# A change to a kernel

A Trainium2 kernel in raw Bass. Each change is traced through the code before it is run; then its result is given, and at the end why.

## The inputs

From the reference program:

~~~python
D_MODEL = 1024
BATCH = 1
SEQ = 512
DEPTH = 2
N_MIXERS = 2
RMS_EPS = 1e-6
ROPE_THETA = 10000.0
NEG_INF = -1e30
N_NSA_LAYERS = (DEPTH + 1) // 2
N_MLA_LAYERS = DEPTH // 2
NSA_HEADS = 16
NSA_HEAD_DIM = D_MODEL // NSA_HEADS
NSA_KV_GROUPS = 4
NSA_HEADS_PER_GROUP = NSA_HEADS // NSA_KV_GROUPS
CMP_LEN = 32
CMP_STRIDE = 16
CMP_CHUNKS = CMP_LEN // CMP_STRIDE
CMP_HIDDEN = 128
SEL_LEN = 64
SEL_RATIO = SEL_LEN // CMP_STRIDE
SEL_TOPK = 16
SEL_FORCE = 1e4
WINDOW = 512
NSA_Q_BLOCK = 64
NSA_Q_DIM = NSA_HEADS * NSA_HEAD_DIM
NSA_KV_DIM = NSA_KV_GROUPS * NSA_HEAD_DIM
NSA_IN_DIM = NSA_Q_DIM + 6 * NSA_KV_DIM + 3 * NSA_HEADS
MLA_HEADS = 8
MLA_NOPE_DIM = 128
MLA_ROPE_DIM = 64
MLA_V_DIM = 128
MLA_Q_LORA = 256
MLA_KV_LORA = 256
MLA_IN_DIM = MLA_Q_LORA + MLA_KV_LORA + MLA_ROPE_DIM
ATTN_Q_BLOCK = 128
MOE_GROUPS = 8
MOE_EXPERTS_PER_GROUP = 8
MOE_EXPERTS = MOE_GROUPS * MOE_EXPERTS_PER_GROUP
MOE_TOP_K = 2
MOE_FF = 256
MOE_BLOCK = 128
~~~

The reference program's inputs, by name, type and shape:

~~~text
x: float32 [1, 512, 1024]
norm_mix: float32 [2, 1024]
norm_ffn: float32 [2, 1024]
nsa_w_in: float32 [1, 1024, 2608]
nsa_cmp_pos: float32 [1, 2, 32, 64]
nsa_cmp_w1: float32 [1, 2, 2048, 128]
nsa_cmp_w2: float32 [1, 2, 128, 64]
nsa_q_norm: float32 [1, 64]
nsa_k_norm: float32 [1, 3, 64]
nsa_w_out: float32 [1, 1024, 1024]
mla_w_in: float32 [1, 1024, 576]
mla_q_lat_norm: float32 [1, 256]
mla_kv_lat_norm: float32 [1, 256]
mla_w_uq: float32 [1, 256, 1536]
mla_w_ukv: float32 [1, 256, 2048]
mla_q_nope_norm: float32 [1, 128]
mla_q_rope_norm: float32 [1, 64]
mla_k_nope_norm: float32 [1, 128]
mla_k_rope_norm: float32 [1, 64]
mla_w_out: float32 [1, 1024, 1024]
moe_w_group: float32 [2, 1024, 8]
moe_b_group: float32 [2, 8]
moe_w_expert: float32 [2, 1024, 64]
moe_b_expert: float32 [2, 64]
moe_w_gate: float32 [2, 64, 1024, 256]
moe_w_up: float32 [2, 64, 1024, 256]
moe_w_down: float32 [2, 64, 256, 1024]
~~~

## The kernel

This version passes the check below. Parts that the changes do not touch are left out, as marked.

~~~python
from contextlib import ExitStack
import numpy as np
import concourse.bass as bass
from concourse import mybir
F32 = mybir.dt.float32
I32 = mybir.dt.int32
BF16 = mybir.dt.bfloat16
U32 = mybir.dt.uint32
ALU = mybir.AluOpType
ACT = mybir.ActivationFunctionType
AX = mybir.AxisListType.X
P = 128
D = 1024
S = 512
TILES = S // P
KD = D // P
# ... lines 17 to 21 left out
EXPERTS = GROUPS * PER_GROUP
ROUTER = GROUPS + EXPERTS
TOPK = 2
FF = 256
ROWS = S * TOPK
CHUNKS = ROWS // P
BLOCK = 64
SLOTS = 4
# ... lines 30 to 33 left out
DH = 64
# ... lines 35 to 37 left out
CMP_SLOTS = 32
# ... lines 39 to 48 left out
NOPE = 128
ROPE = 64
QK = NOPE + ROPE
VDIM = 128
LORA = 256
# ... lines 54 to 58 left out
MLA_SCALE = QK ** -0.5
class Chain:
    def __init__(self, engine, semaphore):
        self.engine, self.semaphore, self.count, self.turn = engine, semaphore, 0, None
# ... lines 63 to 70 left out
        self.turn, self.each, self.before = turn, each, self.count
    def leave(self, turns):
        assert self.count - self.before == self.each, (self.count - self.before, self.each)
        self.turn = None
        self.count = self.before + turns * self.each
    def mark(self, instruction):
        self.count = self.count + 1
        instruction.then_inc(self.semaphore, 1)
    def join(self):
        self.engine.wait_ge(self.semaphore, self.value())
def build(nc, a, out, stages):
    with ExitStack() as ctx:
        def sb(name, shape, dt=F32):
            return ctx.enter_context(nc.sbuf_tensor("sb_" + name, shape, dt))
        def sem(name):
            return ctx.enter_context(nc.semaphore(name))
        ps = ctx.enter_context(nc.psum_tensor("ps", [P, 8, 512], F32))
# ... lines 88 to 93 left out
        ident = sb("ident", [P, P])
        minus_half = sb("minus_half", [P, 1])
        ring = sb("ring", [P, SLOTS, 3, KD * FF])
        xsT = sb("xsT", [P, KD, ROWS + BLOCK])
# ... lines 98 to 101 left out
        y_sb = sb("y_sb", [P, 2, 512])
# ... lines 103 to 126 left out
        pos = sb("pos", [P, TOPK, TILES])
        pos_u = sb("pos_u", [P, TOPK * TILES], U32)
        wt = sb("wt", [P, TOPK, TILES])
        count = sb("count", [P, 6, EXPERTS])
# ... lines 131 to 140 left out
        def xs_in(c):
            rows = hT[:, :, :].rearrange("p k n -> p (k n)") if c < CHUNKS // 2 else h[:, :, :].rearrange("p t n -> p (t n)")
            return rows[:, c % (CHUNKS // 2) * D:(c % (CHUNKS // 2) + 1) * D]
# ... lines 144 to 146 left out
        sorted_space = xsT[:, :, :].rearrange("p k n -> p (k n)")
        low_hot = sorted_space[:, 0:8 * P].rearrange("p (c n) -> p c n", c=TOPK * TILES)
        high_hot = sorted_space[:, 8 * P:8 * P + 64].rearrange("p (c n) -> p c n", c=TOPK * TILES)
        pos_low = sb("pos_low", [P, TOPK * TILES], U32)
        pos_high = sb("pos_high", [P, TOPK * TILES], U32)
        col_no = sb("col_no", [P, P])
# ... lines 153 to 160 stand in the diff
        scratch = xsT[:, :, :].rearrange("p k n -> p (k n)")
        h_space = h[:, :, :].rearrange("p t n -> p (t n)")
        hT_space = hT[:, :, :].rearrange("p k n -> p (k n)")
        tri = sb("tri", [P, P])
        turn = sb("turn", [P, 2, TILES, ROPE])
        def cut(space, at, *shape):
            size = int(np.prod(shape))
            v = space[:, at:at + size]
            if len(shape) == 2:
                v = v.rearrange("p (a b) -> p a b", a=shape[0])
            if len(shape) == 3:
                v = v.rearrange("p (a b c) -> p a b c", a=shape[0], b=shape[1])
            return v, at + size
        mla_gain = sb("mla_gain", [P, 2 * LORA + 2 * QK])
        mean_sq = sb("mean_sq", [P, 3, TILES])
        w_uq, at = cut(work, 0, 2, HEADS * QK)
        w_ukv, at = cut(work, at, 2, HEADS * KV_HEAD)
        m_probs, end = cut(work, 0, 4, 2, S)
        m_probsT, end = cut(work, end, 2, 2, S)
        assert end <= at
        qnT, at = cut(work, at, HEADS, S)
        knT, at = cut(work, at, HEADS, S)
        qrT, at = cut(work, at, MLA_PAIRS, S)
        krT, at = cut(work, at, S)
        assert at <= (SLOTS - 1) * 3 * KD * FF
        v_mla, _ = cut(h_space, 0, TILES, D)
        mla_w_out, _ = cut(scratch, 0, KD, D)
        cT, at = cut(scratch, 0, 4, S)
        c_rows, at = cut(scratch, at, 2, MLA_IN)
        kr_one, at = cut(scratch, at, TILES, ROPE)
# ... lines 191 to 204 stand in the diff
        w_in, _ = cut(slot0, 0, KD, MLA_IN)
        half_space = block_flat
        w_kv, _ = cut(slot0, 0, KD, KV_GROUPS * 2 * DH)
        w_odd, at = cut(slot0, 0, KD, GROUP_IN)
        qn_T, at = cut(slot0, at, 2, 2, S)
        last_normed, at = cut(slot0, 0, NORMED)
        last_rotated, at = cut(slot0, at, 4, P)
        last_first, at = cut(slot0, at, NORMED)
        last_second, at = cut(slot0, at, NORMED)
        assert at <= KD * GROUP_IN
        w_even, at = cut(scratch, 0, KD, GROUP_IN)
        cmp_w1, at = cut(scratch, at, CMP_LEN, CMP_HIDDEN)
        nsa_w_out, _ = cut(scratch, 0, KD, D)
        cmp_mask, at = cut(scratch, at, 2, TILES, CMP_SLOTS)
        k_blocks, at = cut(scratch, at, KV_GROUPS, 2 * CMP_SLOTS)
        qk_T, at = cut(work, 0, KV_GROUPS, 4, S)
        v_all, at = cut(work, at, TILES, KV_GROUPS, 2 * DH)
        cmp_PT, at = cut(work, at, KV_GROUPS, S)
        n_probs, early = cut(work, at, 4, 2, S)
        n_probsT, late = cut(work, early, 2, 2, S)
        kc_T, at = cut(work, at, KV_GROUPS + 1, S)
        normed, at = cut(work, at, 2, NORMED)
        rotated, at = cut(work, at, 4, P)
        assert at <= early
        rope_first, at = cut(work, early, NORMED)
        rope_second, at = cut(work, at, NORMED)
        nsa_gain, at = cut(work, at, SHARE + 3, DH)
        cmp_w2, at = cut(work, at, 2, DH)
        w_gates, at = cut(work, at, KD, GATES)
        assert at <= late
        cos_t, at = cut(h_space, 0, TILES, SHARE + 2, DH)
        sin_t, at = cut(h_space, at, TILES, SHARE + 2, DH)
        row_sq, at = cut(h_space, at, NORMED)
        gates, at = cut(h_space, at, TILES, GATES)
        cmp_probs, at = cut(half_space, 0, TILES * SHARE, CMP_SLOTS)
        gates_T, _ = cut(half_space, 0, S)
        cmp_p4 = cmp_probs.rearrange("p (t r) n -> p t r n", t=TILES)
        hidden, at = cut(half_space, at, 2, KV_GROUPS * CMP_SLOTS)
        k_cmp, at = cut(half_space, at, 2, DH)
        v_blocks, at = cut(y_flat, 0, KV_GROUPS, 2, P)
# ... lines 245 to 288 left out
        n_scaled = sem("n_scaled")
        n_turned = sem("n_turned")
# ... lines 291 to 296 stand in the diff
        mla_up_loaded = sem("mla_up_loaded")
        out_loaded = sem("out_loaded")
# ... lines 299 to 317 left out
        x_ready = sem("x_ready")
# ... lines 319 to 336 left out
        pos_ready = sem("pos_ready")
# ... lines 338 to 343 left out
        weights_loaded = [sem(f"weights_loaded{i}") for i in range(SLOTS)]
        block_ready = sem("block_ready")
        up_done = sem("up_done")
        silu_done = sem("silu_done")
# ... lines 348 to 350 left out
        down_done = sem("down_done")
        y_ready = sem("y_ready")
        y_written = [sem(f"y_written{u}") for u in range(2)]
        y_seen = sem("y_seen")
        extra_sent = sem("extra_sent")
        extra_made = sem("extra_made")
        ex = [{n: sem(f"extra{l}_{n}") for n in
               ("loaded", "block", "up", "silu", "hid", "turned", "hidT", "down", "y", "written")}
# ... lines 359 to 361 left out
        OUT_PARTS = 2 * TILES
        UP_BANKS = (0, 3)
# ... lines 364 to 372 stand in the diff
            return 4 + 2 * (s % 2)
        def unit_bank(u):
# ... lines 375 to 392 left out
        def _(sp):
            for t in range(TILES):
                sp.dma_start(x[:, t, :], a["x"][t * P:(t + 1) * P, :]).then_inc(x_loaded[t], 16)
            def moe_loads(l):
                done = l * EXPERTS
                for u in range(SLOTS):
                    if l > 0 and u == 0:
                        sp.wait_ge(down_done, done)
# ... lines 401 to 409 left out
                with sp.Fori(1, EXPERTS // SLOTS) as i:
                    for u in range(SLOTS):
                        sp.wait_ge(down_done, (i - 1) * SLOTS + (done + u + 1))
                        expert_weights(sp, l, i * SLOTS + u, u).then_inc(weights_loaded[u], 16)
# ... lines 414 to 420 stand in the diff
                        sp.wait_ge(ex[l]["down"], q + 1)
                        expert_weights(sp, l, e, 0).then_inc(ex[l]["loaded"], 16)
                    sp.wait_ge(ex[l]["down"], n + 1)
                    sp.sem_inc(y_seen, 1)
            mixers = [0]
            def mla_loads():
                sp.wait_ge(down_done, EXPERTS - 3)
                sp.dma_start(w_in, a["mla_w_in"].rearrange("(p k) n -> p k n", k=KD)).then_inc(mla_in_loaded, 16)
                sp.wait_ge(down_done, EXPERTS - 2)
                sp.dma_start(w_uq, a["mla_w_uq"].rearrange("(c p) n -> p c n", p=P)).then_inc(mla_up_loaded, 16)
                sp.wait_ge(down_done, EXPERTS - 1)
# ... lines 432 to 435 left out
            def nsa_loads():
# ... lines 437 to 444 left out
                sp.dma_start(w_odd, a["nsa_w_group"][1]).then_inc(odd_loaded, 16)
                sp.wait_ge(unit_done, TILES)
# ... lines 447 to 452 stand in the diff
                sp.dma_start(nsa_w_out, a["nsa_w_out"]).then_inc(out_loaded, 16)
            for ph in range(PHASES):
# ... lines 455 to 462 left out
            sp.wait_ge(x_ready, TILES * (len(stages)))
# ... lines 464 to 467 left out
        def _(pool):
# ... lines 469 to 480 left out
            step(pool.affine_select(out=ident[:, :], in_=ones[:, :], compare_op=ALU.is_equal, fill=0.0,
                                    base=0, pattern=[[-1, P]], channel_multiplier=1))
            step(pool.affine_select(out=below[:, :], in_=ones[:, :], compare_op=ALU.is_gt, fill=0.0,
                                    base=0, pattern=[[1, P]], channel_multiplier=-1))
# ... lines 485 to 504 left out
            pool.affine_select(out=tri[:, :], in_=tri[:, :], compare_op=ALU.is_ge, fill=NEG,
                               base=0, pattern=[[-1, P]], channel_multiplier=1).then_inc(consts_ready, 1)
# ... lines 507 to 510 left out
            def unit_scales(u):
                pool.wait_ge(u_summed, u + 1)
                step(pool.tensor_scalar(unit_ms[:, u % 2, :], unit_ms[:, u % 2, :], EPS, None, ALU.add))
                pool.tensor_tensor(unit_ms[:, u % 2, :], unit_ms[:, u % 2, :],
                                   minus_half[:, 0:1].to_broadcast([P, SHARE + 2]), ALU.pow).then_inc(u_scales, 1)
            def nsa_scales():
                for u in range(UNITS):
                    unit_scales(u)
                    if u == 0:
                        pool.dma_start(mla_gain[:, :], a["mla_gain"].partition_broadcast(P)).then_inc(small_loaded, 16)
                        pool.dma_start(mla_cols[:, :], a["mla_cols"]).then_inc(small_loaded, 16)
# ... lines 522 to 534 left out
            def moe_moves(l):
                pool.wait_ge(token_ready, l + 1)
                pool.wait_ge(rows_sent, 16 * TILES * (l + 1))
                for c in range(CHUNKS):
                    pool.indirect_dma_start(
                        out=xs_in(c), out_offset=None, in_=h_dram,
                        in_offset=bass.IndirectOffsetOnAxis(ap=token_of[:, c:c + 1], axis=0)).then_inc(rows_landed[c], 16)
                pool.wait_ge(tables_ready, l + 1)
                for j in range(2):
# ... lines 544 to 552 stand in the diff
                            out_offset=bass.IndirectOffsetOnAxis(ap=row_now[:, u:u + 1], axis=0),
# ... lines 554 to 568 stand in the diff
                    pool.wait_ge(ssq_ready, (n - 1) * TILES + t + 1)
                    step(pool.tensor_scalar(rstd[:, t:t + 1], ssq[:, t:t + 1], EPS, None, ALU.add))
                    pool.tensor_tensor(rstd[:, t:t + 1], rstd[:, t:t + 1], minus_half[:, 0:1], ALU.pow).then_inc(rstd_ready, 1)
# ... lines 572 to 584 left out
        def _(act):
            norms = [0]
            turns = [0]
# ... lines 588 to 591 left out
            def norm_squares(layer=None):
                n, m = norms[0], turns[0]
                norms[0] += 1
                def square(t):
                    if n == 0:
                        act.wait_ge(x_loaded[t], 16)
                    else:
                        act.wait_ge(x_ready, TILES * n - TILES + t + 1)
# ... lines 600 to 616 left out
            def moe_act(l):
# ... lines 618 to 622 left out
                base = l * EXPERTS
                def gate(done, u):
                    act.wait_ge(up_done, done + 1)
                    nc.scalar.activation(silu[:, :], ps[:, UP_BANKS[u], 0:P], ACT.Silu).then_inc(silu_done, 1)
                def turn_hidden(done):
                    act.wait_ge(hid_turned, done + 1)
                    nc.scalar.copy(hidT[:, :], ps[:, 1, 0:P]).then_inc(hidT_ready, 1)
# ... lines 630 to 637 left out
                turn_hidden(base)
                chunk_half(3)
                chunk_half(4)
                gate(base + 1, 1)
                chunk_half(5)
# ... lines 643 to 649 stand in the diff
                        turn_hidden(done)
                n = act.value_load(extra_n[0:1, l:l + 1], min_val=0, max_val=MAX_EXTRA)
# ... lines 652 to 658 stand in the diff
                        act.wait_ge(s["up"], q + 1)
                        nc.scalar.activation(silu[:, :], ps[:, 0, 0:P], ACT.Silu).then_inc(s["silu"], 1)
                        act.wait_ge(s["turned"], q + 1)
                        nc.scalar.copy(hidT[:, :], ps[:, 1, 0:P]).then_inc(s["hidT"], 1)
                        act.wait_ge(s["y"], q + 1)
                        for j in range(2):
                            act.dma_start(ys_dram[bass.ds(row, BLOCK), j * 512:(j + 1) * 512],
# ... lines 666 to 671 stand in the diff
                    act.wait_ge(c_done, t + 1)
                    if t >= 2:
                        act.wait_ge(c_turned, t - 1)
                    for j, (lo, hi) in enumerate(((0, LORA), (LORA, 2 * LORA), (2 * LORA, MLA_IN))):
                        bank = ps[:, 4 + 2 * (t % 2), lo:hi] if j < 2 else ps[:, 5 + 2 * (t % 2), 0:ROPE]
                        last = nc.scalar.activation(c_rows[:, t % 2, lo:hi], bank, ACT.Square, scale=(hi - lo) ** -0.5,
                                                    accum_out=mean_sq[:, j, t:t + 1])
                    last.then_inc(c_squares, 1)
                    if t >= 1:
                        act.wait_ge(c_turned, t)
                        nc.scalar.copy(cT[:, :, (t - 1) * P:t * P], ps[:, (t - 1) % 2, :].rearrange("p (c n) -> p c n", c=4)).then_inc(cT_ready, 1)
                def unit_rows(u):
# ... lines 684 to 693 left out
                    nc.scalar.activation(m_squares[:, 4 * NOPE:].rearrange("p (r d) -> p r d", r=2), q[:, :, NOPE:QK], ACT.Square,
                                         scale=ROPE ** -0.5).then_inc(u_squared, 1)
                    nc.scalar.copy(v_mla[:, t, 2 * pair * VDIM:(2 * pair + 2) * VDIM].rearrange("p (r d) -> p r d", r=2),
                                   kv[:, :, NOPE:KV_HEAD]).then_inc(v_taken, 1)
                def unit_columns(u):
# ... lines 699 to 701 left out
                    if u == 0:
                        act.wait_ge(mla_col_ready, 1)
# ... lines 704 to 706 left out
                    nc.scalar.copy(qrT[:, pair, cols], ps[:, 1, 0:P]).then_inc(qk_taken, 1)
# ... lines 708 to 710 left out
                nc.scalar.copy(cT[:, :, (t - 1) * P:t * P], ps[:, (t - 1) % 2, :].rearrange("p (c n) -> p c n", c=4)).then_inc(cT_ready, 1)
                for u in range(1, MLA_UNITS):
                    unit_rows(u)
                    if u == 3:
                        act.wait_ge(kr_turned, 1)
                        nc.scalar.copy(krT, ps[:, 1, :]).then_inc(krT_ready, 1)
# ... lines 717 to 729 left out
                for s in range(MLA_STEPS):
# ... lines 731 to 734 left out
                    nc.scalar.copy(m_probsT[:, s % 2, :, 0:n], ps[:, 2:4, 0:n]).then_inc(nT_ready, 1)
                    if s + 2 < MLA_STEPS:
                        exps(s + 2)
            def nsa_act():
                act.dma_start(gain[:, :], a["norm_mix"][0:1, :].partition_broadcast(P)).then_inc(first_gain, 16)
                norm_squares()
                for g in range(KV_GROUPS):
                    act.wait_ge(kv_done, g + 1)
                    nc.scalar.copy(kc_T[:, g, :], ps[:, 5 + g % 3, :]).then_inc(kv_taken, 1)
                act.wait_ge(gates_done, 1)
                nc.scalar.activation(gates_T[0:GATES, :], ps[0:GATES, 3, :], ACT.Exp, scale=-1.0).then_inc(gates_exp, 1)
                def unit_rows(u):
# ... lines 747 to 751 left out
                    nc.scalar.copy(v_all[:, t, g, :], ps[:, unit_bank(u), NORMED:GROUP_IN]).then_inc(v_taken, 1)
# ... lines 753 to 776 left out
                def spread_values():
                    act.wait_ge(cmp_products, 2)
                    for r in range(SHARE):
                        rows = slice(r * CMP_SLOTS, (r + 1) * CMP_SLOTS)
# ... lines 781 to 839 left out
        def _(pe):
# ... lines 841 to 854 left out
            def turn_tile(rows, n, t, after):
                pe.wait_ge(h_ready, n * TILES + t + 1)
                for half in range(2):
                    if t >= 2:
                        pe.wait_ge(hT_dve if half else hT_act, n * TILES + t - 1)
# ... lines 860 to 884 left out
            def turn_sums(l, n, t):
                pe.wait_ge(x_ready, TILES * 2 * l + t + 1)
                for half in range(2):
                    if t >= 2:
                        pe.wait_ge(hT_dve if half else hT_act, n * TILES + t - 1)
# ... lines 890 to 914 left out
            def moe_pe(l):
                pe.wait_ge(hots_ready, l + 1)
                for c in range(TOPK * TILES):
                    last = nc.tensor.matmul(ps[:, 0, 0:CHUNKS], low_hot[:, c, :], high_hot[:, c, :],
                                            start=(c == 0), stop=(c == TOPK * TILES - 1))
                last.then_inc(inverted, 1)
# ... lines 921 to 927 stand in the diff
                    pe.wait_ge(hid_done, n + (base + 1))
                    nc.tensor.transpose(ps[:, 1, 0:P], hid[:, :], ident[:, :]).then_inc(hid_turned, 1)
                def finish(n, u):
                    pe.wait_ge(hidT_ready, n + (base + 1))
                    expert_down(ring[:, u]).then_inc(down_done, 1)
                def down(n, u, turn):
                    turn_hidden(n)
                    finish(n, u)
# ... lines 936 to 953 left out
                up(1, 1, 0)
                turn_chunk(5)
                turn_chunk(6)
                turn_hidden(1)
# ... lines 958 to 971 stand in the diff
                pe.wait_ge(tables_ready, l + 1)
                n = pe.value_load(extra_n[0:1, l:l + 1], min_val=0, max_val=MAX_EXTRA)
                with pe.If(n > 0):
                    with pe.Fori(0, n) as q:
                        pe.wait_ge(s["block"], q + 1)
                        pe.wait_ge(s["loaded"], q * 16 + 16)
                        expert(ring[:, 0], x_block[:, 0], UP_BANKS[0]).then_inc(s["up"], 1)
# ... lines 979 to 986 stand in the diff
                mixers[0] += 1
                pe.wait_ge(out_loaded, 16 * (n + 1))
                turn = norms[0]
                norms[0] += 1
                def product(t, half, ks):
# ... lines 992 to 1013 left out
            def mla_pe():
# ... lines 1015 to 1058 left out
                def unit_columns(u):
# ... lines 1060 to 1069 left out
                    nc.tensor.transpose(ps[:, 1, 0:P], m_rotated[:, u % 2, :], ident[:, :]).then_inc(u_turned, 1)
# ... lines 1071 to 1088 left out
                def scores(s):
# ... lines 1090 to 1102 left out
                    for r in range(2):
                        rows = slice(r * ROPE, (r + 1) * ROPE)
# ... lines 1105 to 1144 left out
            def nsa_pe():
# ... lines 1146 to 1203 left out
                def pack():
# ... lines 1205 to 1207 left out
                    for m in range(CMP_LEN):
                        where = slice(m, m + CMP_STRIDE * (N_CMP - 1) + 1, CMP_STRIDE)
                        for a2 in range(2):
                            rows = slice(a2 * DH, (a2 + 1) * DH)
# ... lines 1212 to 1264 left out
                def scores(s):
# ... lines 1266 to 1275 left out
                    for r in range(2):
                        rows = slice(r * DH, (r + 1) * DH)
# ... lines 1278 to 1339 left out
        def _(dve):
            step = Chain(dve, dve_step)
            norms = [0]
            turns = [0]
# ... lines 1344 to 1368 left out
            def scale_router(l):
                dve.wait_ge(router_loaded, 48 * (l + 1))
                nc.vector.tensor_tensor(w_router[:, :, :], w_router[:, :, :],
                                        router_gain[:, :].unsqueeze(2).to_broadcast([P, KD, ROUTER]), ALU.mult
                                        ).then_inc(router_scaled, 1)
            def pick_tile(l, t):
# ... lines 1375 to 1383 left out
                first, second = e_best[:, t, 0:1], e_best[:, t, 1:2]
# ... lines 1385 to 1403 left out
                v.tensor_tensor(pick[:, 2, t, :], pick[:, 0, t, :], pick[:, 1, t, :], ALU.add).then_inc(picks_ready, 1)
            def route(l):
                v = nc.vector
                dve.wait_ge(counted, (l + 1) * TILES)
                total, upto, start, blocks, b_upto, b_from = (count[:, i] for i in range(6))
# ... lines 1409 to 1416 left out
                v.tensor_copy(pos_u[:, :], pos[:, :, :].rearrange("p k t -> p (k t)")).then_inc(pos_ready, 1)
                dve.wait_ge(pos_ready, l + 1)
# ... lines 1419 to 1431 left out
                v.engine_nop().then_inc(group_shift, 1)
# ... lines 1433 to 1459 left out
                step(v.tensor_reduce(extra_f[:, 0:1], row, AX, ALU.add))
                v.tensor_copy(extra_i[:, :], extra_f[:, 0:2]).then_inc(tables_ready, 1)
                dve.wait_ge(group_exp, 2 * (l + 1))
                step(v.tensor_reduce(w_work[:, 2], shares, AX, ALU.add))
# ... lines 1464 to 1469 stand in the diff
                def join_hidden(u):
# ... lines 1471 to 1478 stand in the diff
                def chunk_half(c):
                    dve.wait_ge(chunk_turned, l * CHUNKS + c + 1)
                    nc.vector.tensor_copy(xsT[:, 4:8, c * P:(c + 1) * P],
                                          ps[:, CHUNK_BANK + 2 * (c % 2) + 1, :].rearrange("p (k n) -> p k n", k=4)).then_inc(xsT_dve, 1)
                def first_block(n, chunks):
# ... lines 1484 to 1486 left out
                    nc.vector.tensor_copy(x_block[:, n % 2], xsT[:, :, bass.ds(r, BLOCK)]).then_inc(block_ready, 1)
                chunk_half(0)
                first_block(0, 1)
                dve.wait_ge(silu_done, base + 1)
# ... lines 1491 to 1495 left out
                dve.wait_ge(silu_done, base + 2)
                join_hidden(1)
                for c in range(5, CHUNKS):
                    chunk_half(c)
                first_block(2, CHUNKS)
                first_block(3, CHUNKS)
# ... lines 1502 to 1521 stand in the diff
                        dve.wait_ge(s["silu"], q + 1)
# ... lines 1523 to 1537 stand in the diff
                norm_no, turn_no = norms[0], turns[0]
                norms[0] += 1
                turns[0] += 1
                for t in range(TILES):
# ... lines 1542 to 1544 left out
                    for half in range(2):
                        part = 2 * t + half
                        dve.wait_ge(out_done, n * OUT_PARTS + part + 1)
                        nc.vector.tensor_tensor(x[:, t, half * 512:(half + 1) * 512], x[:, t, half * 512:(half + 1) * 512],
                                                ps[:, 4 + part % OUT_BANKS, :], ALU.add).then_inc(out_added, 1)
# ... lines 1550 to 1552 left out
                    nc.vector.engine_nop().then_inc(x_ready, 1)
                turned_half(turn_no, TILES - 1)
                scale(norm_no, TILES - 1)
                pick_tile(layer, TILES - 1)
# ... lines 1557 to 1578 stand in the diff
                    for j, (lo, hi) in enumerate(((0, LORA), (LORA, 2 * LORA))):
                        step.mark(v.scalar_tensor_tensor(out=c_rows[:, t % 2, lo:hi], in0=ps[:, 4 + 2 * (t % 2), lo:hi],
                                                         scalar=mean_sq[:, j, t:t + 1], in1=g_lat[:, lo:hi],
                                                         op0=ALU.mult, op1=ALU.mult))
                    step(v.scalar_tensor_tensor(out=kr_one[:, t, :], in0=ps[:, 5 + 2 * (t % 2), 0:ROPE],
                                                scalar=mean_sq[:, 2, t:t + 1], in1=g_kr, op0=ALU.mult, op1=ALU.mult))
                    v.engine_nop().then_inc(c_ready, 1)
                def rotate_key():
# ... lines 1587 to 1589 left out
                    v.tensor_tensor(kr_rows, rope_a.unsqueeze(2).to_broadcast([P, TILES, 2, ROPE]),
                                    rope_b.unsqueeze(2).to_broadcast([P, TILES, 2, ROPE]), ALU.add).then_inc(kr_staged, 1)
                def unit_sums(u):
# ... lines 1593 to 1596 left out
                    v.tensor_reduce(unit_ms[:, u % 2, 4:6], m_squares[:, 4 * NOPE:].rearrange("p (r d) -> p r d", r=2), AX,
                                    ALU.add).then_inc(u_summed, 1)
                def unit_norm(u):
# ... lines 1600 to 1602 left out
                    rows = m_normed[:, u % 2, :].rearrange("p (r d) -> p r d", r=4)
# ... lines 1604 to 1612 left out
                def unit_rotate(u):
# ... lines 1614 to 1618 left out
                    v.tensor_tensor(m_rotated[:, u % 2, :].rearrange("p (r d) -> p r d", r=2), m_first, m_second,
                                    ALU.add).then_inc(u_rotated, 1)
# ... lines 1621 to 1654 left out
            def nsa_dve():
# ... lines 1656 to 1659 left out
                v.engine_nop().then_inc(nsa_consts, 1)
# ... lines 1661 to 1667 left out
                half = DH // 2
                heads = SHARE + 2
                def spread(tables, lo, hi):
                    return tables[:, :, lo:hi].unsqueeze(2).to_broadcast([P, TILES, heads, hi - lo])
                def gains_of(lo, hi):
                    return nsa_gain[:, 0:heads, lo:hi].unsqueeze(1).to_broadcast([P, TILES, heads, hi - lo])
# ... lines 1674 to 1691 left out
                def unit_rotate(u):
# ... lines 1693 to 1695 left out
                    rows = unit_normed(u).rearrange("p (r d) -> p r d", d=DH)
                    first = raw_first.rearrange("p (r d) -> p r d", d=DH)
# ... lines 1698 to 1720 left out
                def place_keys():
                    dve.wait_ge(cmp_products, 3)
                    for r in range(2):
                        rows = slice(r * DH, (r + 1) * DH)
# ... lines 1725 to 1808 left out
def layout(inputs):
    arrays = {}
    for name, value in inputs.items():
# ... lines 1812 to 1819 left out
        elif name == "moe_w_gate":
            down = np.asarray(inputs["moe_w_down"])
# ... lines 1822 to 1881 left out
~~~

## The check

Each version is built for the chip and then run in the instruction-level simulator with its race detector on. The run must end, and the outputs must be finite and agree with the reference within bounds. A version can fail by a data race, a semaphore race, a deadlock, NaN or inf, wrong values, a read of memory that it has not written, or a refusal by the build. The simulator fills memory that was never written with NaN and refuses most reads of bytes that still belong to an earlier tile. The race detector takes semaphore waits and drains, with what follows from them, as order. Queue order serves between TensorE's matmuls and transposes, except in the row-tile case below; on another engine it does not order a compute instruction's write after an earlier compute instruction's read, whatever the distance. It also counts as data races, when nothing orders them, two engines on one PSUM bank and 32-partition quadrant, reads included; two matmuls from different row tiles of one tiling mode into one bank and quadrant; and two Pool instructions in which different Q7 cores both read or both write the same 16 partitions, the cores being counted from each operand's start partition. A wait on an engine's compute instruction covers its earlier compute instructions. Most reads of SBUF or PSUM bytes last written under another tensor's name are refused, padding included.

## Change 1, to the kernel above

~~~diff
--- before.py
+++ after.py
@@ -153,8 +153,10 @@
         chunk_no = sb("chunk_no", [P, CHUNKS])
         token_no = sb("token_no", [P, TOPK, TILES])
         token_of = sb("token_of", [P, CHUNKS], U32)
-        y_in = xsT[:, :, :].rearrange("p k n -> p (k n)")[:, 0:TOPK * TILES * D].rearrange(
-            "p (b n) -> p b n", b=TOPK * TILES)
+        kept_end = sb("kept_end", [P, 2])
+        kept_in = sb("kept_in", [P, 3, TOPK * TILES])
+        kept_slot = sb("kept_slot", [P, 2, TOPK * TILES])
+        sent_wt = sb("sent_wt", [P, TOPK * TILES])
         h_dram = nc.dram_tensor("token_rows", (S, D), F32, kind="Internal").ap()
         ys_dram = nc.dram_tensor("expert_rows", (ROWS, D), F32, kind="Internal").ap()
         work = ring[:, 1:SLOTS].rearrange("p s i n -> p (s i n)")
@@ -191,14 +193,17 @@
         kr_rows, at = cut(scratch, at, TILES, 2, ROPE)
         rope_a, at = cut(scratch, at, TILES, ROPE)
         rope_b, at = cut(scratch, at, TILES, ROPE)
+        m_cos, at = cut(scratch, at, TILES, 2, ROPE)
+        m_sin, at = cut(scratch, at, TILES, 2, ROPE)
+        hits, end = cut(scratch, at, TOPK * TILES, BLOCK)
+        shares_of, end = cut(scratch, end, 2, TILES, 2 * BLOCK)
+        shares_T, end = cut(scratch, end, 2, S)
         m_squares, at = cut(scratch, at, 4 * NOPE + 2 * ROPE)
         m_normed, at = cut(scratch, at, 2, 4 * NOPE)
         m_rope, at = cut(scratch, at, 2, ROPE)
         m_first, at = cut(scratch, at, 2, ROPE)
         m_second, at = cut(scratch, at, 2, ROPE)
         m_rotated, at = cut(scratch, at, 2, 2 * ROPE)
-        m_cos, at = cut(scratch, at, TILES, 2, ROPE)
-        m_sin, at = cut(scratch, at, TILES, 2, ROPE)
         mla_cols = sb("mla_cols", [P, 2])
         mla_col = sb("mla_col", [P, 1])
         slot0 = ring[:, 0].rearrange("p i n -> p (i n)")
@@ -291,6 +296,13 @@
         nT_ready = sem("nT_ready")
         n_weighed = sem("n_weighed")
         o_out = sem("o_out")
+        sent_ready = sem("sent_ready")
+        shares_made = sem("shares_made")
+        shares_turned = sem("shares_turned")
+        shares_ready = sem("shares_ready")
+        y_kept = sem("y_kept")
+        rows_filled = sem("rows_filled")
+        kept_done = sem("kept_done")
         mla_col_ready = sem("mla_col_ready")
         small_loaded = sem("small_loaded")
         mla_in_loaded = sem("mla_in_loaded")
@@ -364,9 +376,13 @@
         OUT_BANKS = 2
         CHUNK_BANK = 4
         FIRST = 2
+        SENT = EXPERTS - 2
+        SENT_PAIRS = SENT // 2
         FFN_ROWS = (1, 3)
         SMALL = 16 * 2
         NSA_SMALL = 16 * 6
+        def kept_bank(t):
+            return (4, 6, 0, 2)[t]
         def mla_bank(u):
             return 2 + 2 * (u % 3)
         def mla_score_bank(s):
@@ -414,7 +430,7 @@
                 sp.wait_ge(extra_made, 16 * 2 * (l + 1))
                 n = sp.value_load(extra_n[0:1, l:l + 1], min_val=0, max_val=MAX_EXTRA)
                 with sp.If(n > 0):
-                    sp.wait_ge(down_done, done + EXPERTS)
+                    sp.wait_ge(down_done, done + SENT)
                     sp.sem_inc(ex[l]["down"], 1)
                     with sp.Fori(0, n) as q:
                         e = sp.value_load(extra_t[0:1, l, 0, bass.ds(q, 1)], min_val=0, max_val=EXPERTS - 1)
@@ -447,6 +463,8 @@
                 sp.dma_start(w_even, a["nsa_w_group"][2]).then_inc(even_loaded, 16)
                 sp.wait_ge(unit_done, 2 * TILES)
                 sp.dma_start(w_odd, a["nsa_w_group"][3]).then_inc(odd_loaded, 16)
+                for part in range(ROWS // S):
+                    sp.dma_start(ys_dram[part * S:(part + 1) * S, :], a["x"]).then_inc(rows_filled, 16)
                 sp.wait_ge(unit_done, 3 * TILES)
                 sp.wait_ge(cmp_products, 1)
                 mixers[0] += 1
@@ -544,9 +562,11 @@
                     pool.dma_start(extra_t[0:1, l, j, :], extra_i[0:MAX_EXTRA, j:j + 1]).then_inc(extra_made, 16)
                 if l + 1 < LAYERS and 3 in stages:
                     load_router(l + 1)
-                with pool.Fori(0, EXPERTS // 2) as i:
+                if l == 0:
+                    pool.wait_ge(rows_filled, 16 * (ROWS // S))
+                with pool.Fori(0, SENT_PAIRS) as i:
                     for u in range(2):
-                        pool.wait_ge(y_ready, i * 2 + (l * EXPERTS + u + 1))
+                        pool.wait_ge(y_ready, i * 2 + (l * SENT + u + 1))
                         pool.sem_inc(y_seen, 1)
                         pool.indirect_dma_start(
                             out=ys_dram.rearrange("r (j n) -> (r j) n", j=2),
@@ -554,15 +574,16 @@
                             in_=y_sb[:, u, :], in_offset=None, bounds_check=2 * ROWS - 1, oob_is_err=False
                         ).then_inc(y_written[u], 16)
                 for u in range(2):
-                    pool.wait_ge(y_written[u], 8 * EXPERTS * (l + 1))
+                    pool.wait_ge(y_written[u], 16 * SENT_PAIRS * (l + 1))
                 pool.wait_ge(extra_sent, l + 1)
-                pool.wait_ge(pos_ready, l + 1)
+                pool.wait_ge(sent_ready, l + 1)
                 for t in range(TILES):
                     for k in range(TOPK):
                         c = k * TILES + t
                         pool.indirect_dma_start(
-                            out=y_in[:, c, :], out_offset=None, in_=ys_dram,
-                            in_offset=bass.IndirectOffsetOnAxis(ap=pos_u[:, c:c + 1], axis=0)
+                            out=xs_in(c), out_offset=None, in_=ys_dram,
+                            in_offset=bass.IndirectOffsetOnAxis(ap=pos_u[:, c:c + 1], axis=0),
+                            bounds_check=ROWS - 1, oob_is_err=False
                         ).then_inc(rows_landed[c], 16)
             def norm_scales(n):
                 for t in range(TILES):
@@ -643,7 +664,7 @@
                 chunk_half(6)
                 turn_hidden(base + 1)
                 chunk_half(7)
-                with act.Fori(1, EXPERTS // 2) as i:
+                with act.Fori(1, SENT_PAIRS) as i:
                     for u in range(2):
                         done = i * 2 + (base + u)
                         gate(done, u)
@@ -652,7 +673,7 @@
                 s = ex[l]
                 with act.If(n > 0):
                     for u in range(2):
-                        act.wait_ge(y_written[u], 8 * (base + EXPERTS))
+                        act.wait_ge(y_written[u], 16 * SENT_PAIRS * (l + 1))
                     act.wait_ge(extra_made, 16 * 2 * (l + 1))
                     with act.Fori(0, n) as q:
                         row = act.value_load(extra_t[0:1, l, 1, bass.ds(q, 1)], min_val=0, max_val=ROWS - BLOCK)
@@ -666,6 +687,12 @@
                                           y_sb[j * BLOCK:(j + 1) * BLOCK, 0, :]).then_inc(s["written"], 16)
                         act.wait_ge(s["written"], q * 32 + 32)
                 nc.scalar.nop().then_inc(extra_sent, 1)
+                gate(base + SENT, 0)
+                turn_hidden(base + SENT)
+                act.wait_ge(shares_turned, l + 1)
+                nc.scalar.copy(shares_T, ps[:, 4:6, :]).then_inc(shares_ready, 1)
+                gate(base + SENT + 1, 1)
+                turn_hidden(base + SENT + 1)
             def mla_act():
                 norm_squares()
                 for t in range(TILES):
@@ -921,7 +948,7 @@
                 base = l * EXPERTS
                 loads = l * (EXPERTS // SLOTS)
                 def up(n, u, turn):
-                    pe.wait_ge(block_ready, n + (l * (EXPERTS + 2) + 1))
+                    pe.wait_ge(block_ready, n + (base + 1))
                     pe.wait_ge(weights_loaded[u], (turn + (loads + 1)) * 16)
                     expert(ring[:, u], x_block[:, u % 2], UP_BANKS[u % 2]).then_inc(up_done, 1)
                 def turn_hidden(n):
@@ -958,14 +985,14 @@
                 turn_chunk(7)
                 finish(1, 1)
                 up(FIRST, FIRST, 0)
-                turns = (EXPERTS - FIRST - 2) // SLOTS
+                turns = (SENT - FIRST) // SLOTS - 1
                 with pe.Fori(0, turns) as i:
                     for u in range(SLOTS):
                         n = u + FIRST
                         up(i * SLOTS + (n + 1), (n + 1) % SLOTS, i + (n + 1) // SLOTS)
                         down(i * SLOTS + n, n % SLOTS, i + n // SLOTS)
-                for n in range(EXPERTS - 2, EXPERTS):
-                    if n + 1 < EXPERTS:
+                for n in range(SENT - SLOTS, SENT):
+                    if n + 1 < SENT:
                         up(n + 1, (n + 1) % SLOTS, (n + 1) // SLOTS)
                     down(n, n % SLOTS, n // SLOTS)
                 s = ex[l]
@@ -979,8 +1006,36 @@
                         pe.wait_ge(s["hid"], q + 1)
                         nc.tensor.transpose(ps[:, 1, 0:P], hid[:, :], ident[:, :]).then_inc(s["turned"], 1)
                         pe.wait_ge(s["hidT"], q + 1)
-                        pe.wait_ge(y_ready, base + EXPERTS)
+                        pe.wait_ge(y_ready, (l + 1) * SENT)
                         expert_down(ring[:, 0]).then_inc(s["down"], 1)
+                def kept_sums(t, u):
+                    if u == 0 and t == 0:
+                        pe.wait_ge(shares_ready, l + 1)
+                    if t == 0 or (u == 1 and t == 2):
+                        pe.wait_ge(y_kept, 2 * l + u + 1)
+                    for j in range(2):
+                        rows = slice(j * BLOCK, (j + 1) * BLOCK)
+                        last = nc.tensor.matmul(ps[:, kept_bank(t) + j, :], shares_T[rows, u, t * P:(t + 1) * P], y_sb[rows, u, :],
+                                                start=(u == 0), stop=(u == 1))
+                    if u == 1:
+                        last.then_inc(kept_done, 1)
+                n = SENT
+                up(n, n % SLOTS, n // SLOTS)
+                pe.wait_ge(shares_made, l + 1)
+                for u in range(2):
+                    for t in range(TILES):
+                        last = nc.tensor.transpose(ps[:, 4 + u, t * P:(t + 1) * P], shares_of[:, u, t, :], ident[:, :])
+                last.then_inc(shares_turned, 1)
+                up(n + 1, (n + 1) % SLOTS, (n + 1) // SLOTS)
+                down(n, n % SLOTS, n // SLOTS)
+                kept_sums(0, 0)
+                kept_sums(1, 0)
+                down(n + 1, (n + 1) % SLOTS, (n + 1) // SLOTS)
+                kept_sums(0, 1)
+                kept_sums(1, 1)
+                for t in range(2, TILES):
+                    for u in range(2):
+                        kept_sums(t, u)
             def project_out(w, layer):
                 pe.wait_ge(o_out, PAIRS + layer * MLA_PAIRS)
                 n = mixers[0]
@@ -1464,6 +1519,56 @@
                 step(v.scalar_tensor_tensor(out=w_work[:, 2], in0=w_work[:, 1], scalar=1.0, in1=w_work[:, 2], op0=ALU.add, op1=ALU.mult))
                 step(v.reciprocal(wt[:, 0], w_work[:, 2]))
                 step(v.tensor_tensor(wt[:, 1], wt[:, 0], w_work[:, 1], ALU.mult))
+            def split_rows(l):
+                v = nc.vector
+                upto, start = count[:, 1], count[:, 2]
+                pos8 = pos[:, :, :].rearrange("p k t -> p (k t)")
+                wt8 = wt[:, :, :].rearrange("p k t -> p (k t)")
+                step(v.scalar_tensor_tensor(out=kept_end[:, :], in0=start[:, SENT:EXPERTS], scalar=float(BLOCK),
+                                            in1=upto[:, SENT:EXPERTS], op0=ALU.add, op1=ALU.min))
+                for u in range(2):
+                    first = start[:, SENT + u:SENT + u + 1]
+                    step.mark(v.tensor_scalar(kept_in[:, u], pos8, kept_end[:, u:u + 1], None, ALU.is_lt))
+                    step(v.tensor_scalar(kept_slot[:, u], pos8, first, None, ALU.subtract))
+                    step(v.scalar_tensor_tensor(out=kept_in[:, u], in0=kept_slot[:, u], scalar=0.0, in1=kept_in[:, u],
+                                                op0=ALU.is_ge, op1=ALU.mult))
+                    step(v.scalar_tensor_tensor(out=kept_slot[:, u], in0=kept_slot[:, u], scalar=float(ROWS), in1=kept_in[:, u],
+                                                op0=ALU.subtract, op1=ALU.mult))
+                    step(v.tensor_scalar(kept_slot[:, u], kept_slot[:, u], float(ROWS), None, ALU.add))
+                step(v.tensor_tensor(kept_in[:, 2], kept_in[:, 0], kept_in[:, 1], ALU.add))
+                step(v.tensor_tensor(kept_in[:, 0], kept_in[:, 2], wt8, ALU.mult))
+                step.mark(v.tensor_tensor(sent_wt[:, :], wt8, kept_in[:, 0], ALU.subtract))
+                step(v.scalar_tensor_tensor(out=kept_in[:, 2], in0=kept_in[:, 2], scalar=float(4 * ROWS), in1=pos8,
+                                            op0=ALU.mult, op1=ALU.add))
+                v.tensor_copy(pos_u[:, :], kept_in[:, 2]).then_inc(sent_ready, 1)
+            def spread_shares(l):
+                v = nc.vector
+                wt8 = wt[:, :, :].rearrange("p k t -> p (k t)")
+                for u in range(2):
+                    step(v.tensor_tensor(hits, col_no[:, 0:BLOCK].unsqueeze(1).to_broadcast([P, TOPK * TILES, BLOCK]),
+                                         kept_slot[:, u].unsqueeze(2).to_broadcast([P, TOPK * TILES, BLOCK]), ALU.is_equal))
+                    step(v.tensor_tensor(hits, hits, wt8.unsqueeze(2).to_broadcast([P, TOPK * TILES, BLOCK]), ALU.mult))
+                    step(v.tensor_tensor(shares_of[:, u].rearrange("p t (j n) -> p t j n", j=2),
+                                              hits[:, 0:TILES].unsqueeze(2).to_broadcast([P, TILES, 2, BLOCK]),
+                                              hits[:, TILES:2 * TILES].unsqueeze(2).to_broadcast([P, TILES, 2, BLOCK]), ALU.add))
+                step.join()
+                v.engine_nop().then_inc(shares_made, 1)
+            def mla_tables():
+                v = nc.vector
+                scale_router(1)
+                g_qr = mla_gain[:, 2 * LORA + NOPE:2 * LORA + QK]
+                half = ROPE // 2
+                dve.wait_ge(small_loaded, SMALL)
+                step.mark(v.tensor_tensor(mla_col[:, :], mla_cols[:, 0:1], mla_cols[:, 1:2], ALU.mult))
+                step(v.tensor_scalar(g_qr, g_qr, MLA_SCALE, None, ALU.mult))
+                v.tensor_scalar(mla_col[:, :], mla_col[:, :], MLA_SCALE, None, ALU.mult).then_inc(mla_col_ready, 1)
+                def spread(table, lo, hi):
+                    return table[:, :, lo:hi].unsqueeze(2).to_broadcast([P, TILES, 2, hi - lo])
+                def gains_of(lo, hi):
+                    return g_qr[:, lo:hi].unsqueeze(1).unsqueeze(1).to_broadcast([P, TILES, 2, hi - lo])
+                step.mark(v.tensor_tensor(m_cos, spread(turn[:, 0], 0, ROPE), gains_of(0, ROPE), ALU.mult))
+                step.mark(v.tensor_tensor(m_sin[:, :, :, 0:half], spread(turn[:, 1], 0, half), gains_of(half, ROPE), ALU.mult))
+                step(v.tensor_tensor(m_sin[:, :, :, half:ROPE], spread(turn[:, 1], half, ROPE), gains_of(0, half), ALU.mult))
             def moe_dve(l):
                 route(l)
                 base = l * EXPERTS
@@ -1471,8 +1576,8 @@
                     nc.vector.tensor_tensor(hid[:, :], silu[:, :], ps[:, UP_BANKS[u], P:2 * P], ALU.mult).then_inc(hid_done, 1)
                 def keep_rows(i, u):
                     dve.wait_ge(down_done, i * 2 + (base + u + 1))
-                    if l > 0 or not isinstance(i, int):
-                        dve.wait_ge(y_written[u], i * 16 + 16 * (EXPERTS // 2) * l)
+                    if l > 0 or not isinstance(i, int) or i > 0:
+                        dve.wait_ge(y_written[u], i * 16 + 16 * SENT_PAIRS * l)
                     nc.vector.tensor_copy(row_now[:, u:u + 1], row_of[:, bass.ds(i * 2 + u, 1)])
                     nc.vector.tensor_copy(y_sb[:, u, :], ps[:, 2, :]).then_inc(y_ready, 1)
                 dve.wait_ge(tables_ready, l + 1)
@@ -1502,20 +1607,26 @@
                 keep_rows(0, 1)
                 def take_block(where, buffer):
                     return nc.vector.tensor_copy(x_block[:, buffer], xsT[:, :, bass.ds(where, BLOCK)])
-                with dve.Fori(1, EXPERTS // 2) as i:
+                with dve.Fori(1, SENT_PAIRS - 1) as i:
                     for u in range(2):
                         dve.wait_ge(silu_done, i * 2 + (base + u + 1))
                         join_hidden(u)
                         r = dve.value_load(start_i[0:1, l, bass.ds(i * 2 + (u + 2), 1)], min_val=0, max_val=ROWS)
                         take_block(r, u).then_inc(block_ready, 1)
                         keep_rows(i, u)
+                for u in range(2):
+                    dve.wait_ge(silu_done, base + SENT - 2 + u + 1)
+                    join_hidden(u)
+                    if u == 0:
+                        split_rows(l)
+                    keep_rows(SENT_PAIRS - 1, u)
                 s = ex[l]
                 n = dve.value_load(extra_n[0:1, l:l + 1], min_val=0, max_val=MAX_EXTRA)
                 with dve.If(n > 0):
                     for u in range(2):
-                        dve.wait_ge(y_written[u], 8 * (base + EXPERTS))
+                        dve.wait_ge(y_written[u], 16 * SENT_PAIRS * (l + 1))
                     dve.wait_ge(extra_made, 16 * 2 * (l + 1))
-                    dve.wait_ge(block_ready, (EXPERTS + 2) * (l + 1))
+                    dve.wait_ge(block_ready, base + SENT)
                     with dve.Fori(0, n) as q:
                         r = dve.value_load(extra_t[0:1, l, 1, bass.ds(q, 1)], min_val=0, max_val=ROWS)
                         take_block(r, 0).then_inc(s["block"], 1)
@@ -1523,15 +1634,34 @@
                         nc.vector.tensor_tensor(hid[:, :], silu[:, :], ps[:, 0, P:2 * P], ALU.mult).then_inc(s["hid"], 1)
                         dve.wait_ge(s["down"], q + 2)
                         nc.vector.tensor_copy(y_sb[:, 0, :], ps[:, 2, :]).then_inc(s["y"], 1)
+                for u in range(2):
+                    r = dve.value_load(start_i[0:1, l, SENT + u:SENT + u + 1], min_val=0, max_val=ROWS)
+                    take_block(r, u).then_inc(block_ready, 1)
+                dve.wait_ge(block_ready, base + SENT + 2)
+                spread_shares(l)
+                def keep_here(u):
+                    dve.wait_ge(down_done, base + SENT + u + 1)
+                    if u == 0:
+                        dve.wait_ge(extra_sent, l + 1)
+                    dve.wait_ge(y_written[u], 16 * SENT_PAIRS * (l + 1))
+                    nc.vector.tensor_copy(y_sb[:, u, :], ps[:, 2, :]).then_inc(y_kept, 1)
+                dve.wait_ge(silu_done, base + SENT + 1)
+                join_hidden(0)
+                if l == 0:
+                    mla_tables()
+                keep_here(0)
+                dve.wait_ge(silu_done, base + SENT + 2)
+                join_hidden(1)
+                keep_here(1)
                 for t in range(TILES):
                     for k in range(TOPK):
                         c = k * TILES + t
                         dve.wait_ge(rows_landed[c], 32 * l + 32)
-                        add = nc.vector.scalar_tensor_tensor(out=x[:, t, :], in0=y_in[:, c, :], scalar=wt[:, k, t:t + 1],
-                                                             in1=x[:, t, :], op0=ALU.mult, op1=ALU.add)
-                        if k < TOPK - 1:
-                            step(add)
-                    add.then_inc(x_ready, 1)
+                        step(nc.vector.scalar_tensor_tensor(out=x[:, t, :], in0=xs_in(c), scalar=sent_wt[:, c:c + 1],
+                                                            in1=x[:, t, :], op0=ALU.mult, op1=ALU.add))
+                    dve.wait_ge(kept_done, l * TILES + t + 1)
+                    nc.vector.tensor_tensor(x[:, t, :], x[:, t, :], ps[:, kept_bank(t):kept_bank(t) + 2, :].rearrange("p b n -> p (b n)"),
+                                            ALU.add).then_inc(x_ready, 1)
             def add_output(layer):
                 n = mixers[0]
                 mixers[0] += 1
@@ -1557,22 +1687,9 @@
             mixers = [0]
             def mla_dve():
                 v = nc.vector
-                scale_router(1)
                 g_lat = mla_gain[:, 0:2 * LORA]
-                g_qr = mla_gain[:, 2 * LORA + NOPE:2 * LORA + QK]
                 g_kr = mla_gain[:, 2 * LORA + QK + NOPE:2 * LORA + 2 * QK]
                 half = ROPE // 2
-                dve.wait_ge(small_loaded, SMALL)
-                step.mark(v.tensor_tensor(mla_col[:, :], mla_cols[:, 0:1], mla_cols[:, 1:2], ALU.mult))
-                step(v.tensor_scalar(g_qr, g_qr, MLA_SCALE, None, ALU.mult))
-                v.tensor_scalar(mla_col[:, :], mla_col[:, :], MLA_SCALE, None, ALU.mult).then_inc(mla_col_ready, 1)
-                def spread(table, lo, hi):
-                    return table[:, :, lo:hi].unsqueeze(2).to_broadcast([P, TILES, 2, hi - lo])
-                def gains_of(lo, hi):
-                    return g_qr[:, lo:hi].unsqueeze(1).unsqueeze(1).to_broadcast([P, TILES, 2, hi - lo])
-                step.mark(v.tensor_tensor(m_cos, spread(turn[:, 0], 0, ROPE), gains_of(0, ROPE), ALU.mult))
-                step.mark(v.tensor_tensor(m_sin[:, :, :, 0:half], spread(turn[:, 1], 0, half), gains_of(half, ROPE), ALU.mult))
-                step(v.tensor_tensor(m_sin[:, :, :, half:ROPE], spread(turn[:, 1], half, ROPE), gains_of(0, half), ALU.mult))
                 norm()
                 for t in range(TILES):
                     dve.wait_ge(c_scales, t + 1)
~~~

### Trace

1. Hunks in order.
 - 153: `y_in` goes; `kept_end`, `kept_in`, `kept_slot` and `sent_wt` come.
 - 191: `m_cos`/`m_sin` move up in `scratch`; `hits`, `shares_of`, `shares_T` overlay what follows.
 - 291: seven semaphores.
 - 364: `SENT`=62, `SENT_PAIRS`=31, `kept_bank`=(4,6,0,2).
 - SP: extras wait for 62 downs; NSA loads fill `ys_dram` from `a["x"]`.
 - Pool: 31 send pairs, gather into `xs_in(c)` with a bounds check.
 - ACT: loop to 31; two late gates and the `shares_T` copy.
 - PE: shorter loop, `kept_sums`, share transposes.
 - DVE: `split_rows`, `spread_shares`, `mla_tables` (moved from `mla_dve`), `keep_here`, new combine.

2. Space in `scratch`: cT 2048, c_rows 2·576, kr_one 256, kr_rows 512, rope_a and rope_b 256 each, so m_cos starts at 4480 and m_sin ends at 5504. `hits` ends at 6016, `shares_of` at 7040, `shares_T` at 8064; `xsT` holds 8·1088 = 8704. The new SBUF names add 200 data bytes per partition.

3. SP fill. `ys_dram[part * S:(part + 1) * S, :]` takes 512 rows, twice; `a["x"]` has 512×1024. Two DMAs share `rows_filled`, and Pool waits for the total, 32, before its first scatter, so no partial count is trusted, as the Trainium skill's DMA page demands. Layer 1 needs no refill.

4. PE counts. `turns` = 60//4 − 1 = 14: the loop downs experts 2..57 and ups 3..58. The tail range(58, 62) ups 59..61 and downs 58..61. Then 62 uses slot 2 and 63 slot 3, turn 15. SP loads 62 after down 59 and 63 after down 60. No gap.

5. `block_ready`: four first blocks, then i = 1..29 takes experts 4..61, making 62; the two late blocks make 64. So `n + (base + 1)` fits both layers. x_block 0 is rewritten for 62 after `silu_done` base+61, hence after up 60; an extra's read of it ends before DVE leaves its loop, through `s["silu"]`.

6. Send counts. DVE makes 62 `y_ready` per layer: pairs 0, 1..29 and 30. Pool waits `i*2 + l*62+u+1` and gives 16·31 = 496 per `y_written[u]`. The static last pair waits 480+496l, thanks to `or i > 0`. Layer 1's first pair waits 496.

7. Does early extra loading overwrite live weights? SP waits for 62 downs, so expert 60 has finished with slot 0. Experts 62 and 63 use slots 2 and 3. The MLA loads follow on SP after the extra loop; w_in takes slot 0, w_uq slot 1 after down 62, w_ukv reaches into slot 2 after the 63rd down. Closed.

8. Late pipeline, deadlock test. DVE takes blocks 62 and 63 and signals `shares_made`. PE: up 62, transposes, up 63, then waits for hid 63. ACT: gate(62), waiting hid_turned. DVE: after silu 63 joins hidden. PE transposes, ACT copies hidT, PE downs 62. ACT then meets `shares_turned`, already given, and copies `shares_T`. DVE runs `mla_tables`, whose waits rest on earlier Pool loads, then `keep_here(0)`, whose `extra_sent` comes from ACT before gate(62). PE gets shares_ready and `y_kept` 1. The second expert follows the same way. No cycle.

9. Single buffers. ACT rewrites `silu` for 63 only after hid_turned for 62, hence after DVE read it. `hid` is rewritten after silu 64, which follows that transpose. Bank 2: down 63 waits through hid_done for `join_hidden(1)`, which follows `keep_here(0)`. `y_sb[0]` is free after y_written and extra_sent.

10. PSUM. Transposes fill banks 4 and 5; ACT reads them, and `kept_sums(0, 0)` waits `shares_ready` before overwriting. Tile 1 has banks 6, 7. Tile 2 uses 0, 1: bank 0's readers ended before hid 63 and bank 1's with hidT_ready. Tile 3 uses 2, 3: bank 2 was released by the second `y_kept`, bank 3 by silu and hid 64. DVE reads each pair after its own `kept_done`.

11. Do the 64-row matmuls put two row tiles in one bank? j=0 (rows 0–63) always writes bank b, j=1 (rows 64–127) always b+1, for both u. So each bank takes one row tile. `start` at u=0 and accumulate at u=1 give one group per bank, which the skill's PSUM page permits.

12. Share values. `kept_slot` becomes pos−start for rows in [start, min(start+64, upto)), else 1024, which no column 0..63 matches. `hits` carries wt; both k halves are added and duplicated for j, so the transpose gives partition 64j+n, matching the `y_sb` layout sent by the extra path. Rows beyond 64 retain sent_wt and the extra's row.

13. Skipped gathers. A kept position becomes pos+4096 > 1023 and leaves its destination alone. That destination holds the token rows gathered earlier under `h`/`hT` names, finite, multiplied by sent_wt = 0. No unwritten byte.

14. Gather against older readers: PE's chunk turns precede down_done, y_ready and Pool's wait. Gather against the next norm: does a copy into hT meet DVE's reading of later chunks? `turn_tile` waits `h_ready`; the DVE code shows `scale` there and `norm()` after the whole combine, so that order follows. `turn_sums` waits only for mixer counts. Where ACT's squares put their elementwise output is left out; the verdict cannot rest on it.

15. Same-engine order. `split_rows` and `spread_shares` step between dependent operations; the marked ops are joined by the next step. `dve.wait_ge(block_ready, base + SENT + 2)` completes the xsT reads before `hits` or m_cos is written. pos_u's layer-1 rewrite follows `rows_landed`, so its index reads are over.

16. Moved tables. `mla_tables` retains the small_loaded and router_loaded waits. m_cos and m_sin at 4480..5504 are disjoint from shares_T, and the gather no longer lands in xsT. m_squares overlays `hits` and `shares_of` only after x_ready, and kept_done precedes x_ready.

17. Forecast: counts and hand-overs close. The riskiest new access is gathering into h/hT beside the following norm; DVE's program order ahead of `h_ready` closes the printed part of it. Some doubt remains for left-out norm lines. A pass is expected.

Verdict before the run: it passes the check (chance of passing: 77 in 100).

### Result

The version passed the check.

## Why change 1 passed

A near version failed with a data race:

~~~text
RaceCondition: Single-core race (core 0)
WRITE(sb_row_now) without proper synchronization with prior op READ(sb_row_now) that updates y_written0 to 480, but this WRITE only waited on y_written0 >= 464.
Prior Instruction I-500 :  PL DMACopy out=[dt.float32@expert_rows_set:[[512, 2048], [1, 512]]] in=[dt.float32@sb_y_sb_set:[[1024, 128], [1, 512]], dt.uint32@sb_row_now_set:[[2, 128], [1, 1]], R[Pool_val_2047_498]] queue=qPoolDynamic mode=Copy oob_is_err=False cce_op=AluOpType.bypass single_packet=False ant_dge_precooked=False  update:S[y_written0]+=16
[cut]
~~~

From that version to this one (the hunks that bear on the fault; 5 others are left out):

~~~diff
--- before.py
+++ after.py
@@ -1572,5 +1577,5 @@
                 def keep_rows(i, u):
                     dve.wait_ge(down_done, i * 2 + (base + u + 1))
-                    if l > 0 or not isinstance(i, int):
+                    if l > 0 or not isinstance(i, int) or i > 0:
                         dve.wait_ge(y_written[u], i * 16 + 16 * SENT_PAIRS * l)
                     nc.vector.tensor_copy(row_now[:, u:u + 1], row_of[:, bass.ds(i * 2 + u, 1)])
~~~

The easiest place to break is the last send pair, which the change peels out of the DVE loop. `keep_rows(SENT_PAIRS - 1, u)` is called with a Python int, 30. The old guard, `if l > 0 or not isinstance(i, int):`, waited for every loop trip and skipped only the static first pair of layer 0, which has nothing before it. In the kernel before the change the last pair was a loop trip, so the loop protected it.

In the near version the peeled pair in layer 0 passes an int and skips the wait. The last wait on the semaphore was loop trip 29's, 29·16 = 464. Pair 29's scatter, the message's I-500, still reads `row_now` and raises `y_written0` to 480. The message names that pair: a WRITE of `sb_row_now` that "only waited on y_written0 >= 464". `y_sb[:, 0, :]`, which the next copy rewrites, is likely exposed the same way; the printed part of the message does not report it.

`or i > 0` makes the peeled call wait 30·16 = 480. The rule, that a compute instruction may rewrite a buffer read by a DMA only once that DMA is known complete, here by its full count, is what the message enforces; the Trainium skill's DMA page says only the full count means all has landed. The remaining differing lines are not exercised by this message.

On a chip. No chip run of this version is shown, and a pass in the simulator leaves that open.

The trace in hindsight. The forecast was right. Step 6 decided it: the last pair waits 480+496l "thanks to `or i > 0`", and 30·16 = 480 and 31·16 = 496 recount correctly. False in step 14: "`turn_sums` waits only for mixer counts"; it also waits `hT_dve if half else hT_act` from `t >= 2`. Step 17 called the gather into h/hT the riskiest access; the near version broke at `row_now` instead. Step 14 rested on left-out norm lines and step 12 on the left-out meaning of `upto`. The pass settles, for the simulator, the doubt about norm lines.

To carry over. When a loop's last trip is peeled into a static call, check that helper guards testing for a static index still issue the buffer-release wait that the loop trip had, and recount its value.
